# A change to a kernel

A Trainium2 kernel in raw Bass. Each change is traced through the code before it is run; then its result is given, and at the end why.

## The inputs

From the reference program:

~~~python
D_MODEL = 1024
BATCH = 1
SEQ = 1024
DEPTH = 1
DEC_BATCH = 8
DEC_SEQ = 8
PAST_LEN = 1024
PAGE_SIZE = 128
MIX_WIDTH = D_MODEL
LRU_WIDTH = MIX_WIDTH // 2
LRU_BLOCKS = 8
LRU_BLOCK = LRU_WIDTH // LRU_BLOCKS
CONV_WIDTH = 4
LRU_C = 8.0
ATTN_HEADS = 8
HEAD_DIM = (MIX_WIDTH - LRU_WIDTH) // ATTN_HEADS
KV_HEADS = 2
GROUP = ATTN_HEADS // KV_HEADS
WINDOW = 128
ROPE_THETA = 10000.0
N_MEM = 256
X_HEADS = 4
X_HEAD_DIM = D_MODEL // X_HEADS
D_FF = 2816
EPS = 1e-6
Q_WIDTH = ATTN_HEADS * HEAD_DIM
KV_WIDTH = KV_HEADS * HEAD_DIM
IN_COLS = 2 * LRU_WIDTH + Q_WIDTH + 2 * KV_WIDTH
kernel_name = 'hymba_rglru_swa_macaron_memxattn_step'
~~~

The reference program's inputs, by name, type and shape:

~~~text
x_prompt: float32 [1, 1024, 1024]
x_sample: float32 [8, 8, 1024]
mem_prompt: float32 [1, 256, 1024]
cache_mem_k: float32 [1, 8, 256, 4, 256]
cache_mem_v: float32 [1, 8, 256, 4, 256]
cache_swa_k: float32 [1, 8, 128, 2, 64]
cache_swa_v: float32 [1, 8, 128, 2, 64]
state_conv: float32 [1, 8, 3, 512]
state_lru_h: float32 [1, 8, 512]
g_ffn1: float32 [1, 1024]
w1_gate: float32 [1, 1024, 2816]
w1_up: float32 [1, 1024, 2816]
w1_down: float32 [1, 2816, 1024]
g_mix: float32 [1, 1024]
w_in: float32 [1, 1024, 1792]
conv_w: float32 [1, 4, 512]
conv_b: float32 [1, 512]
w_a: float32 [1, 8, 64, 64]
b_a: float32 [1, 512]
w_i: float32 [1, 8, 64, 64]
b_i: float32 [1, 512]
lam: float32 [1, 512]
sink: float32 [1, 8]
g_lru_out: float32 [1, 512]
g_attn_out: float32 [1, 512]
w_out: float32 [1, 1024, 1024]
g_xattn: float32 [1, 1024]
g_mem: float32 [1, 1024]
w_cq: float32 [1, 1024, 1024]
w_ck: float32 [1, 1024, 1024]
w_cv: float32 [1, 1024, 1024]
w_co: float32 [1, 1024, 1024]
g_ffn2: float32 [1, 1024]
w2_gate: float32 [1, 1024, 2816]
w2_up: float32 [1, 1024, 2816]
w2_down: float32 [1, 2816, 1024]
g_final: float32 [1024]
~~~

## The kernel

This version passes the check below. Parts that the changes do not touch are left out, as marked.

~~~python
from contextlib import ExitStack
import numpy as np
import concourse.bass as bass
from concourse import mybir
F32 = mybir.dt.float32
F32R = mybir.dt.float32r
ALU = mybir.AluOpType
ACT = mybir.ActivationFunctionType
AX_X = mybir.AxisListType.X
P = 128
D = 1024
KT = D // P
SEQ = 1024
NS, LS = 8, 8
TS = NS * LS
T = TS + SEQ
FF = 2816
FT = FF // P
FI = FT // 2
LRU = 512
LT = LRU // P
HD = 64
NH = 8
WIN = 128
NB = SEQ // WIN
KVH = 2
GRP = NH // KVH
NM = 256
# ... lines 29 to 34 stand in the diff
NC = len(CH)
HALVES = [(0, T // 2), (T // 2, T // 2)]
M_U, M_G, M_Q, M_K, M_V = 0, 4, 8, 12, 13
DOWN_BANKS = (6, 7, 0, 3, 1, 4, 2, 5)
COLS = {}
# ... lines 40 to 43 left out
    COLS[_name] = (_n, _w)
    _n += _w
NCST = _n
SM_CP, SM_CS, SM_HP, SM_HS = 0, LT * 3, LT * 3 + LT * NS * 3, LT * 3 + LT * NS * 3 + LT
NSM = SM_HS + LT * NS
PAIR_IN, PAIR_KV, PAIR_OUT, PAIR_CQ, PAIR_CO, PAIRS = 0, 7, 15, 19, 23, 27
GROUPS = [(PAIR_IN, PAIR_KV, 0, NC), (PAIR_KV, PAIR_OUT, 7 * NC, 0), (PAIR_OUT, PAIRS, 7 * NC, NC)]
NORMS = ("ffn1", "mix", "lru", "mem", "attn", "xattn", "ffn2", "final")
_SQUARES = {"lru": 2 * LT, "mem": 1, "attn": 2 * LT}
SQ0 = {k: sum(_SQUARES.get(j, 2 * KT) for j in NORMS[:n]) for n, k in enumerate(NORMS)}
SUM0 = {k: sum(1 if j == "mem" else NC for j in NORMS[:n]) for n, k in enumerate(NORMS)}
# ... lines 55 to 58 left out
    def __init__(self, eng, sem, base=0):
        self.eng, self.sem, self.base, self.n = eng, sem, base, 0
# ... lines 61 to 66 left out
def build(nc, t_in, t_out):
    ctx = ExitStack()
    with ctx:
        def sem(name):
            return ctx.enter_context(nc.semaphore(name))
# ... lines 72 to 77 left out
        ROW = 4 * T
# ... lines 79 to 87 left out
        rstd = at("rstd", [P, T], RS0)
# ... lines 89 to 94 left out
        cst = at("cst", [P, NCST], C0)
# ... lines 96 to 99 left out
        acc = at("acc", [P, T], ACC0)
        sq = at("sq", [P, T], ACC0 + ROW)
# ... lines 102 to 111 left out
        mix = at("mix", [P, IN_T, T], P0)
# ... lines 113 to 118 left out
        mem_raw = at("mem_raw", [P, KT, NM], P0 + M_G * ROW + 8192)
        lru_rstd = at("lru_rstd", [P, T], P0 + IN_T * ROW)
# ... lines 121 to 141 left out
        memn_hi = here("memn_hi", [P, KT, NM], F32R)
        memn_lo = here("memn_lo", [P, KT, NM], F32R)
# ... lines 144 to 154 left out
        xq = at("xq", [P, KT, T], P0 + 33792)
# ... lines 156 to 165 left out
        y_s = here("y_s", [P, NM])
        ck_T = [here(f"ck_T{s}", [P, KT, NM]) for s in range(2)]
        cv_n = [here(f"cv_n{s}", [P, 2, D]) for s in range(2)]
        y = at("y", [P, KT, T], P0)
        ps = ctx.enter_context(nc.psum_tensor("ps", [P, 8, 512], F32))
        def c_(name, j=0, n=1):
            o, w = COLS[name]
            return cst[:, o + j:o + j + n]
        def cd(name, j):
            return cst[:, bass.ds(j + COLS[name][0], 1)]
        cst_in = sem("cst_in")
        bd_in = sem("bd_in")
        x_in = [sem(f"x_in{c}") for c in range(NC)]
        ones_set = sem("ones_set")
        dve_own = sem("dve_own")
        act_own = sem("act_own")
        act_hi_done, act_lo_done = sem("act_hi_done"), sem("act_lo_done")
        memn_hi_done, memn_lo_done = sem("memn_hi_done"), sem("memn_lo_done")
        sq_done, sq_used = sem("sq_done"), sem("sq_used")
        ssq_mm, ssq_ev = sem("ssq_mm"), sem("ssq_ev")
        rms_done, rstd_done = sem("rms_done"), sem("rstd_done")
# ... lines 187 to 190 left out
        ffn = {"ffn1": ffn_sems("ffn1"), "ffn2": ffn_sems("ffn2")}
# ... lines 192 to 195 left out
        STAGES = ("in", "out", "cq", "co")
        g_ev = {k: sem(f"{k}_ev") for k in STAGES}
        conv_done = sem("conv_done")
        conv_back = sem("conv_back")
        gate_gelu = sem("gate_gelu")
        lru_sp = sem("lru_sp")
        lru_mm = sem("lru_mm")
        lru_ev = sem("lru_ev")
        lru_r = sem("lru_r")
        lru_th = sem("lru_th")
        lru_a = sem("lru_a")
        lru_q = sem("lru_q")
        lru_s = sem("lru_s")
        lru_y = sem("lru_y")
        lru_normed, mem_normed, attn_normed = sem("lru_normed"), sem("mem_normed"), sem("attn_normed")
        swa_tab = sem("swa_tab")
        rope_tab = sem("rope_tab")
        rot_mm, rope_done = sem("rot_mm"), sem("rope_done")
        sc_mm, sc_taken, nmax_done, exp_done, p_done = (
            sem("sc_mm"), sem("sc_taken"), sem("nmax_done"), sem("exp_done"), sem("p_done"))
        pt_mm, pt_ev = sem("pt_mm"), sem("pt_ev")
        vt_mm, vt_ev = sem("vt_mm"), sem("vt_ev")
        pv_mm, o_ev = sem("pv_mm"), sem("o_ev")
        kv_ev = sem("kv_ev")
        rot_ev, v_st, mem_mm = sem("rot_ev"), sem("v_st"), sem("mem_mm")
        swa_own = sem("swa_own")
        mem_in = sem("mem_in")
        kvc_in = sem("kvc_in")
        s_rot_mm, s_rope, s_sc_mm, s_nmax, s_exp, s_p = (
            sem("s_rot_mm"), sem("s_rope"), sem("s_sc_mm"), sem("s_nmax"), sem("s_exp"), sem("s_p"))
        s_pt_mm, s_pt_ev, s_pv_mm, s_o_ev = sem("s_pt_mm"), sem("s_pt_ev"), sem("s_pv_mm"), sem("s_o_ev")
        x_tab = sem("x_tab")
        ck_in = [sem(f"ck_in{s}") for s in range(2)]
        cv_in = [sem(f"cv_in{s}") for s in range(2)]
        x_turned, y_mm, y_ev = sem("x_turned"), sem("y_mm"), sem("y_ev")
# ... lines 231 to 237 stand in the diff
            return t_in["w_plain"][s, p, :, :, :]
        @block.sync
        def _(sp):
# ... lines 241 to 266 left out
            sp.dma_start(cst[:, :], t_in["cst"]).then_inc(cst_in, 16)
# ... lines 268 to 277 left out
            sp.wait_ge(g_ev["in"], 6 + 3)
            sp.dma_start(bd[:, :, :, :], t_in["bd"]).then_inc(bd_in, 16)
            load_pairs(3, PAIR_KV)
            sp.wait_ge(lru_y, LT)
            sp.dma_start(mem_raw[:, :, :], t_in["mem"]).then_inc(mem_in, 16)
            load_pairs(PAIR_KV, PAIR_KV + 1)
            sp.wait_ge(w_mm[1], groups_before(PAIR_KV))
            for dst, src in ((rotm, "rotm"), (rope_cos, "cos"), (rope_sin, "sin"), (ident, "ident")):
                sp.dma_start(dst[:, :], t_in[src]).then_inc(rope_tab, 16)
            sp.dma_start(masks[:, :, :], t_in["masks"]).then_inc(swa_tab, 16)
            sp.wait_ge(lru_normed, LT)
            sp.wait_ge(mem_normed, 1)
# ... lines 290 to 303 left out
            with sp.Fori(1, NS // 2) as i:
                for s in range(2):
                    sp.wait_ge(x_sc_mm, i * 2 + (s - 1))
                    load_keys(i * 2 + s, s)
                    sp.wait_ge(y_mm, i * 2 + (s - 1))
# ... lines 309 to 311 left out
            sp.wait_ge(act_lo_done, SPLIT0["co"] + NC * KT)
# ... lines 313 to 317 left out
        def _(pool):
# ... lines 319 to 364 left out
            pool.wait_ge(rstd_done, SUM0["lru"] + NC)
            for ct in range(LT):
                pool.tensor_tensor(mix[:, M_U + ct, :], mix[:, M_U + ct, :], lru_rstd[:, :], ALU.mult)\
                    .then_inc(lru_normed, 1)
            for s in range(2):
                pool.wait_ge(mem_mm, 1 + s)
                split_plain(s, PAIR_KV + 1)
            with pool.Fori(1, NB // 2) as i:
                for s in range(2):
                    pool.wait_ge(mem_mm, i * 4)
                    split_plain(s, i * 2 + PAIR_KV)
                for s in range(2):
                    pool.wait_ge(mem_mm, i * 4 + (1 + s))
                    split_plain(s, i * 2 + (PAIR_KV + 1))
            for s in range(2):
                pool.wait_ge(mem_mm, 2 * NB)
                split_plain(s, PAIR_OUT)
            split_pairs(PAIR_OUT + 1, PAIRS, PAIR_OUT, 7 * NC)
            f = ffn["ffn2"]
            pool.wait_ge(w_mm[0], groups_before(PAIRS))
            pool.wait_ge(stored, 16 * 9)
# ... lines 386 to 391 stand in the diff
                ins = None
                for n, (wh, wl, ah, al) in enumerate(pairs):
# ... lines 394 to 398 left out
            def product(out, wh, wl, c, feed):
                o, n = CH[c]
                for k in range(KT):
                    if feed:
                        pe.wait_ge(act_lo_done, SPLIT0[feed] + c * KT + k + 1)
# ... lines 404 to 406 left out
            def sum_squares(key, chunks, adds, src=acc):
                pe.wait_ge(sq_used, SQ0[key] + adds)
                for c, (o, n) in enumerate(chunks):
                    if c >= 2:
# ... lines 411 to 417 stand in the diff
                    pe.wait_ge(f["gu_split"], t + 1)
                for c, (o, n) in enumerate(CH):
                    if taken:
                        taken(c)
                    product(ps[:, c, 0:n], w_hi[s], w_lo[s], c, feed).then_inc(f["gate_mm"], 1)
# ... lines 423 to 430 stand in the diff
                    m, c = (n_ % KT, n_ // KT) if by_chunk else divmod(n_, NC)
                    bank = DOWN_BANKS[n_ % 8]
                    o, n = CH[c]
# ... lines 434 to 437 left out
                        pe.wait_ge(f["gate_ev" if bank < 3 else "up_ev"], t_before * NC + bank % 3 + 1)
# ... lines 439 to 445 stand in the diff
                        pe.wait_ge(f["up_ev"], t * NC + c + 1)
                    return taken
                def after_down(j):
                    def taken(c):
                        at_ = max(DOWN_BANKS.index(c), DOWN_BANKS.index(3 + c))
# ... lines 451 to 457 stand in the diff
                    down(f, i - 1, i * 2)
                    gu(f, i * 2 + 1, 1, taken=after_down(i - 1))
                down(f, FI - 1, FT - 1, by_chunk)
            def tile(stage, p, s, n0, feed=None):
                pe.wait_ge(w_split[s], p + 1)
                for c, (o, n) in enumerate(CH):
                    pe.wait_ge(g_ev[stage], n0 + c + 1)
                    ins = product(ps[:, 3 * s + c, 0:n], w_hi[s], w_lo[s], c, feed)
                    ins.then_inc(w_mm[s], 1)
            def plain(stage, pair0, pairs, feed, norm=None):
                tile(stage, pair0, 0, 0, feed=feed)
                if norm:
                    sum_squares(norm, CH, 2 * KT)
                tile(stage, pair0, 1, NC)
                with pe.Fori(1, pairs) as i:
# ... lines 473 to 479 stand in the diff
                    pe.wait_ge(bd_in, 16)
                    pe.wait_ge(ssq_ev, SUM0["mix"] + NC)
                for j in range(2 * NC):
                    n_ = ct * 2 * NC + j
                    o, n = CH[j % NC]
# ... lines 485 to 488 left out
            plain("in", PAIR_IN, 4, "mix", norm="mix")
            for m in range(8, IN_T):
                if m < 8 + LT:
                    lru_gates(m - 8)
                tile("in", m // 2, m % 2, m * NC)
# ... lines 494 to 501 stand in the diff
                return bass.ds(b * WIN + TS, WIN)
            def rotate(b):
                if not (isinstance(b, int) and b == 0):
                    pe.wait_ge(rot_ev, b)
                if not isinstance(b, int) or b > 1:
                    pe.wait_ge(o_ev, b - 1)
                    pe.wait_ge(vt_ev, b - 1)
                    pe.wait_ge(kv_ev, b * 2 - 3)
                pe.matmul(ps[:, 6, :], rotm[:, :], mix[:, M_Q:M_Q + GRP, blk(b)], start=True, stop=True)
                pe.matmul(ps[:, 7, 0:WIN], rotm[:, :], mix[:, M_K, blk(b)], start=True, stop=True)\
                  .then_inc(rot_mm, 1)
            def scores(b):
                pe.wait_ge(rope_done, b + 1)
                pe.wait_ge(sc_taken, b + 1)
# ... lines 516 to 521 left out
                ins.then_inc(sc_mm, 1)
            def turn_v(b):
                pe.wait_ge(v_st, b + 1)
                pe.wait_ge(kv_ev, b * 2 + 1)
                pe.transpose(ps[:, 7, WIN:2 * WIN], v_b[:, :], ident[:, :]).then_inc(vt_mm, 1)
# ... lines 527 to 539 left out
            def memory_tile(b, s, j):
                for slot in ((j,) if s == 0 else (0, 1)):
                    pe.wait_ge(w_split[slot], b + (PAIR_KV + 1))
                pe.wait_ge(kv_ev, b * 2 + j + 1)
# ... lines 544 to 552 left out
                ins.then_inc(mem_mm, 1)
            def block_step(b, s, more=True, rot=True):
                if more:
                    scores(b + 1)
                pe.wait_ge(p_done, b + 1)
# ... lines 558 to 561 left out
                pe.wait_ge(vt_ev, b + 1)
                if rot:
                    pe.wait_ge(rot_ev, b + 3)
# ... lines 565 to 584 left out
            def sample_scores():
                pe.wait_ge(kvc_in, 48)
                pe.wait_ge(s_rope, 1)
                pe.wait_ge(sc_taken, NB + 1)
                for b in range(NS):
                    for kv in range(KVH):
                        r = slice(kv * HD, kv * HD + HD)
                        q = qs_r[r, b, :, :]
                        out = ps[32 * (b % 4):32 * (b % 4) + 32, (b // 4) * 2 + kv, 0:WIN + LS]
                        pe.matmul(out[:, 0:WIN], q, kc_T[r, b, :], start=True, stop=True)
# ... lines 595 to 601 stand in the diff
            pe.wait_ge(memn_lo_done, 1)
            with pe.Fori(0, NB // 2 - 1) as i:
# ... lines 604 to 622 left out
            ins.then_inc(s_pv_mm, 1)
            sum_squares("attn", CH, 2 * LT)
            plain("out", PAIR_OUT, 4, "cat")
# ... lines 626 to 638 stand in the diff
                        ins = pe.matmul(ps[32 * h:32 * h + 32, 2, 0:NM], qs_b[:, 2 * h + d, :],
                                        ck_T[s][:, 2 * h + d, :], start=(d == 0), stop=(d == 1))
                ins.then_inc(x_sc_mm, 1)
            def back():
# ... lines 643 to 649 stand in the diff
                    for mt in range(2):
# ... lines 651 to 656 stand in the diff
                for mt in range(2):
                    ins = pe.transpose(ps[:, 5, mt * P:(mt + 1) * P], ys_m[s][:, mt * P:(mt + 1) * P], x_id[:, :])
                ins.then_inc(x_pt_mm, 1)
            def x_weigh(b, half, s):
                pe.wait_ge(x_pt_ev, b + 2)
                pe.wait_ge(cv_in[s], half * 16 + 16)
# ... lines 663 to 666 left out
                ins.then_inc(y_mm, 1)
                pe.wait_ge(x_o_ev, b + 1)
# ... lines 669 to 671 left out
                                        mem_v[:, mt, kt * P:(kt + 1) * P], xp_T[:, mt, kt // 2, :],
                                        start=(mt == 0), stop=(mt == 1))
# ... lines 674 to 683 stand in the diff
                x_step(i * 2, i, 0)
                x_step(i * 2 + 1, i, 1)
            x_step(NB - 2, NB // 2 - 1, 0)
            x_step(NB - 1, NB // 2 - 1, 1, more=False)
# ... lines 688 to 694 stand in the diff
            def squares(key, tiles, src, ready):
                for m in range(tiles):
                    square(key, m, src(m), ready)
            def square(key, m, src, ready):
                ready(m)
                for h, (o, n) in enumerate(HALVES):
                    if not (isinstance(m, int) and m == 0):
                        act.wait_ge(sq_used, m * 2 + (SQ0[key] + h - 1))
                    act.activation(sq[:, o:o + n], src[:, o:o + n], ACT.Square).then_inc(sq_done, 1)
            def rms(key, chunks=CH, of=rstd):
# ... lines 705 to 715 stand in the diff
                for c, (o, n) in enumerate(CH):
                    act.wait_ge(f["gate_ev"], t * NC + c + 1)
# ... lines 718 to 720 left out
                for c, (o, n) in enumerate(CH):
                    act.wait_ge(f["hid_f"], t * NC + c + 1)
                    act.activation(hid_hi[s][:, o:o + n], hid_t[:, o:o + n], ACT.Copy).then_inc(f["hid_hi"], 1)
            def lru_parameters():
                act.wait_ge(lru_sp, 1)
                act.activation(lrup[:, 2, :], lrup[:, 2, :], ACT.Exp, scale=-1.0).then_inc(lru_sp, 1)
            def ffn_layer(f, between=lambda: None):
                ffn_tile(f, 0, 0, None)
                ffn_tile(f, 1, 1, None)
                between()
                with act.Fori(1, FI) as i:
                    ffn_tile(f, i * 2, 0, i * (NC * KT))
                    ffn_tile(f, i * 2 + 1, 1, i * (NC * KT))
            def x_tile(k):
                return x[:, k, :]
            act.wait_ge(cst_in, 16)
            hi_parts("ffn1", x_tile, "g_ffn1", ready=lambda c: act.wait_ge(x_in[c], 16))
            squares("ffn1", KT, x_tile, lambda m: None)
            rms("ffn1")
            ffn_layer(ffn["ffn1"], lru_parameters)
            hi_parts("mix", x_tile, "g_mix",
                     ready=lambda c: act.wait_ge(ffn["ffn1"]["dn_ev"], 8 + (FI - 1) * NC * KT + KT * (c + 1)))
            squares("mix", KT, x_tile, lambda m: None)
            rms("mix")
            for ct in range(LT):
                act.wait_ge(conv_done, ct + 1)
                act.activation(mix[:, M_U + ct, :], t_conv[:, :], ACT.Copy).then_inc(conv_back, 1)
            for ct in range(LT):
# ... lines 749 to 758 left out
                act.activation(t_conv[:, :], t_a[:, :], ACT.Tanh, scale=lrup[:, 6, ct:ct + 1]).then_inc(lru_th, 1)
                act.activation(t_a[:, :], t_a[:, :], ACT.Exp, scale=lrup[:, 7, ct:ct + 1]).then_inc(lru_a, 1)
                act.wait_ge(lru_q, ct + 1)
                act.activation(t_conv[:, :], t_conv[:, :], ACT.Sqrt).then_inc(lru_s, 1)
                if ct == 0:
                    act.wait_ge(g_ev["in"], 6 + 8 * NC)
                    act.activation(mix[:, M_G:M_G + LT, :], mix[:, M_G:M_G + LT, :], ACT.Gelu_apprx_tanh)\
                       .then_inc(gate_gelu, 1)
            act.wait_ge(lru_y, LT)
# ... lines 768 to 770 left out
            act.activation(mem_sq[:, :, :], mem_raw[:, :, :], ACT.Square).then_inc(sq_done, 1)
            rms("lru", of=lru_rstd)
            rms("mem", [(0, NM)], of=acc)
            act.wait_ge(mem_normed, 1)
            act.wait_ge(w_mm[1], groups_before(PAIR_KV))
            act.activation(memn_hi[:, :, :], mem_raw[:, :, :], ACT.Copy).then_inc(memn_hi_done, 1)
            def exps(b, s):
                act.wait_ge(nmax_done, b + 1)
                for h in range(NH):
                    act.activation(s_m[s][:, h, :], s_m[s][:, h, :], ACT.Exp, bias=st8[:, 1, h:h + 1],
                                   scale=HD ** -0.5, accum_out=st8[:, 4, h:h + 1])
                act.activation(st8[:, 3, :], st8[:, 2, :], ACT.Exp).then_inc(exp_done, 1)
            def take_v(b, s):
                act.wait_ge(vt_mm, b + 1)
                act.activation(v_n[s][:, :], ps[:, 7, WIN:2 * WIN], ACT.Copy).then_inc(vt_ev, 1)
# ... lines 786 to 800 left out
            act.wait_ge(rope_done, NB)
            act.wait_ge(vt_ev, NB)
# ... lines 803 to 805 left out
            act.activation(vs_n[:, :, :], ps[0:LS, 4:6, :], ACT.Copy).then_inc(s_pt_ev, 1)
# ... lines 807 to 820 left out
            act.activation(pcs_T[:, :, :], ps[:, 2, :], ACT.Copy).then_inc(s_pt_ev, 1)
            act.activation(pns_T[:, :, :], ps[0:LS, 3, :], ACT.Copy).then_inc(s_pt_ev, 1)
            def cat_tile(k):
                return mix[:, M_U + k, :] if k < LT else mix[:, M_Q + k - LT, :]
# ... lines 825 to 833 stand in the diff
                def ready(m):
                    act.wait_ge(g_ev[stage], m * NC + (6 + NC))
                for m in range(2):
                    square(key, m, x[:, m, :], ready)
                with act.Fori(2, KT) as m:
                    square(key, m, x[:, m, :], ready)
            plain_squares("out", "xattn")
            act.wait_ge(w_mm[1], groups_before(PAIR_CQ))
            hi_parts("xattn", x_tile, "g_xattn")
            rms("xattn")
            def x_exps(b, s):
                act.wait_ge(x_nmax, b + 1)
# ... lines 846 to 848 left out
                act.activation(ys_m[s][:, :], ps[:, 2, 0:NM], ACT.Exp, bias=yst[:, s * 4 + 1:s * 4 + 2],
                               scale=XD ** -0.5, accum_out=yst[:, s * 4 + 2:s * 4 + 3]).then_inc(x_exp, 1)
# ... lines 851 to 855 left out
            def x_step(b, s, more=True, after=True):
                act.wait_ge(x_turned, b + 1)
                act.activation(xp_T[:, :, :, :], ps[:, 3:5, :], ACT.Copy)
                act.wait_ge(x_pt_mm, b + 1)
                if after:
                    y_back(b - 1)
                act.activation(yp_T[:, :, :], ps[:, 5, 0:2 * P], ACT.Copy).then_inc(x_pt_ev, 1)
                if more:
                    x_exps(b + 1, 1 - s)
                act.wait_ge(y_mm, b + 1)
                act.activation(y_s[:, :], ps[:, 5, NM:2 * NM], ACT.Copy).then_inc(y_ev, 1)
            act.sem_inc(x_exp, 1)
            act.sem_inc(x_pt_ev, 1)
# ... lines 869 to 876 left out
            act.wait_ge(x_pt_mm, NB + 1)
            y_back(NB - 1).then_inc(y_ev, 1)
            act.wait_ge(y_ev, NB + 1)
            act.wait_ge(x_pv_mm, NB)
            act.wait_ge(x_o_ev, 1 + NB)
            hi_parts("co", lambda k: xq[:, k, :])
            plain_squares("co", "ffn2")
            act.wait_ge(w_mm[1], groups_before(PAIRS))
            hi_parts("ffn2", x_tile, "g_ffn2")
            rms("ffn2")
            act.wait_ge(stored, 16 * 9)
# ... lines 888 to 896 stand in the diff
        def _(dve):
            own = Steps(dve, dve_own)
            def take_out(out, src):
                return dve.tensor_scalar(out, src, 1.0, None, ALU.mult)
            def add_square(key, m):
                for h, (o, n) in enumerate(HALVES):
                    dve.wait_ge(sq_done, m * 2 + (SQ0[key] + h + 1))
                    if isinstance(m, int) and m == 0:
                        dve.tensor_copy(acc[:, o:o + n], sq[:, o:o + n]).then_inc(sq_used, 1)
                    else:
# ... lines 907 to 917 stand in the diff
                    if then or c == len(chunks) - 1:
# ... lines 919 to 928 stand in the diff
                            ins = dve.scalar_tensor_tensor(out=act_lo[:, k, o:o + n], in0=src(k)[:, o:o + n],
                                                           scalar=c_(gain, k), in1=hi, op0=ALU.mult,
                                                           op1=ALU.subtract)
                        else:
                            ins = dve.tensor_tensor(act_lo[:, k, o:o + n], src(k)[:, o:o + n], hi, ALU.subtract)
                        ins.then_inc(act_lo_done, 1)
            def ffn_gate(f, t, c):
                o, n = CH[c]
                dve.wait_ge(f["gate_mm"], t * NC + c + 1)
                dve.tensor_tensor(gate_t[:, o:o + n], ps[:, c, 0:n], rstd[:, o:o + n], ALU.mult)\
                   .then_inc(f["gate_ev"], 1)
# ... lines 940 to 955 left out
            def ffn_lo(f, t, s):
                for c, (o, n) in enumerate(CH):
                    dve.wait_ge(f["hid_hi"], t * NC + c + 1)
                    dve.tensor_tensor(hid_lo[s][:, o:o + n], hid_t[:, o:o + n],
                                      hid_hi[s][:, o:o + n].bitcast(F32), ALU.subtract).then_inc(f["hid_lo"], 1)
            def ffn_take(f, j, m, c, n_):
                o, n = CH[c]
                dve.wait_ge(f["dn_mm"], j * (NC * KT) + (n_ + 1))
# ... lines 964 to 970 stand in the diff
                ffn_lo(f, 0, 0)
                ffn_hidden(f, 1)
                ffn_lo(f, 1, 1)
                between()
                with dve.Fori(1, FI) as i:
                    ffn_hidden(f, i * 2)
                    dve.wait_ge(f["dn_ev"], i * (NC * KT) + (8 - NC * KT))
                    for n_ in range(NC * KT):
                        ffn_take(f, i - 1, n_ // NC, n_ % NC, n_)
                    ffn_lo(f, i * 2, 0)
                    ffn_hidden(f, i * 2 + 1)
                    ffn_lo(f, i * 2 + 1, 1)
                dve.wait_ge(f["dn_ev"], (FI - 1) * NC * KT + 8)
            def x_tile(k):
                return x[:, k, :]
            def scaled_take(stage, s, p, dst, chunks=range(NC)):
                for c in chunks:
                    o, n = CH[c]
                    dve.wait_ge(w_mm[s], slot_groups(stage, p, c))
                    dve.tensor_tensor(dst[:, o:o + n], ps[:, 3 * s + c, 0:n], rstd[:, o:o + n], ALU.mult)\
                       .then_inc(g_ev[stage], 1)
# ... lines 992 to 996 left out
            lo_parts("ffn1", x_tile, "g_ffn1")
            for m in range(KT):
                add_square("ffn1", m)
            def lru_parameters():
# ... lines 1001 to 1014 left out
                own.done(dve.tensor_scalar(ser, ser, 16.0, None, ALU.mult))
# ... lines 1016 to 1021 stand in the diff
                    ffn_take(ffn["ffn1"], FI - 1, m, c, c * KT + m)
                dve.wait_ge(ffn["ffn1"]["dn_ev"], (FI - 1) * NC * KT + 8 + (c + 1) * KT)
                if c == NC - 1:
                    dve.sem_inc(g_ev["in"], 6)
# ... lines 1026 to 1032 stand in the diff
            own.base, own.n = own.base + own.n, 0
            dve.wait_ge(g_ev["in"], 6 + 4 * NC)
            for ct in range(LT):
# ... lines 1036 to 1081 left out
            for ct in range(LT):
                lru_gated(ct)
                if ct:
                    scaled_take("in", (ct - 1) % 2, (7 + ct) // 2, mix[:, 7 + ct, :])
                lru_scan(ct)
            scaled_take("in", 1, 5, mix[:, 11, :])
# ... lines 1088 to 1106 stand in the diff
            dve.sem_inc(sc_taken, 1)
            dve.sem_inc(o_ev, 1)
            dve.sem_inc(kv_ev, 1)
            dve.wait_ge(rope_tab, 64)
            def blk(b):
                return bass.ds(b * WIN + TS, WIN)
            def over(ap, n, w):
                return ap.unsqueeze(1).to_broadcast([P, n, w])
            def rope_read(b):
                sin = rope_sin[:, blk(b)]
                dve.wait_ge(rot_mm, b + 1)
                dve.tensor_tensor(rot_q[:, :, :], ps[:, 6, :].rearrange("p (g w) -> p g w", g=GRP),
                                  over(sin, GRP, WIN), ALU.mult)
                dve.tensor_tensor(rot_k[:, :], ps[:, 7, 0:WIN], sin, ALU.mult).then_inc(rot_ev, 1)
            def rope(b, s, steps):
# ... lines 1122 to 1124 left out
                dve.wait_ge(rot_ev, b + 1)
                dve.tensor_tensor(q_r[:, :, :], q_r[:, :, :], rot_q[:, :, :], ALU.add)
                dve.tensor_tensor(k_r[:, s, :], k_r[:, s, :], rot_k[:, :], ALU.add).then_inc(rope_done, 1)
            def add_mask(b, s, mask):
                dve.wait_ge(sc_mm, b + 1)
                dve.tensor_tensor(s_m[s][:, :, :], ps[:, 0:4, :].rearrange("p a (h w) -> p (a h) w", w=2 * WIN),
                                  over(mask, NH, 2 * WIN), ALU.add).then_inc(sc_taken, 1)
            def maxima(b, s, steps):
                dve.wait_ge(sc_taken, b + 2)
# ... lines 1134 to 1136 left out
                dve.tensor_tensor(st8[:, 2, :], st8[:, 1, :], c_("sink", 0, NH), ALU.add).then_inc(nmax_done, 1)
            def probabilities(b, s, steps):
                dve.wait_ge(exp_done, b + 1)
                steps.done(dve.tensor_tensor(st8[:, 5, :], st8[:, 3, :], st8[:, 4, :], ALU.add))
                steps.done(dve.reciprocal(st8[:, 6, :], st8[:, 5, :]))
                dve.tensor_tensor(s_m[s][:, :, :], s_m[s][:, :, :],
                                  st8[:, 6, :].unsqueeze(2).to_broadcast([P, NH, 2 * WIN]), ALU.mult)\
                   .then_inc(p_done, 1)
            def stage_v(b):
                if not (isinstance(b, int) and b == 0):
                    dve.wait_ge(vt_mm, b)
                take_out(v_b[:, :], mix[:, M_V, blk(b)]).then_inc(v_st, 1)
            ROPE_STEPS, SWA_STEPS = 1, 5
            def take_memory(b, s, j):
                dve.wait_ge(mem_mm, b * 2 + j + 1)
                if s == 0:
                    to = mem_kT[:, bass.ds(b + j, 1), :].squeeze(1)
                else:
                    to = mem_v[:, j, bass.ds(b * P - P, 2 * P)]
                take_out(to, ps[:, 7, 256:512]).then_inc(kv_ev, 1)
# ... lines 1157 to 1173 left out
                take_result(b)
            first = Steps(dve, swa_own, 0)
# ... lines 1176 to 1187 stand in the diff
            block_step(NB - 2, 0, rot=False)
            own.base, own.n = own.base + own.n, 0
# ... lines 1190 to 1209 left out
            dve.tensor_tensor(st8[:, 2, 0:4], st8[:, 1, 0:4], c_("sink_s", 0, 4), ALU.add).then_inc(s_nmax, 1)
# ... lines 1211 to 1217 left out
            dve.wait_ge(s_pv_mm, 1)
# ... lines 1219 to 1223 left out
            dve.sem_inc(g_ev["out"], 6)
            def cat_tile(k):
                return mix[:, M_U + k, :] if k < LT else mix[:, M_Q + k - LT, :]
            def attn_norm(c):
                o, n = CH[c]
                for ct in range(LT):
# ... lines 1230 to 1240 stand in the diff
                    for c, (o, n) in enumerate(CH):
                        dve.wait_ge(w_mm[s], slot_groups(stage, p, c))
                        dve.tensor_tensor(to[:, o:o + n], ps[:, 3 * s + c, 0:n], to[:, o:o + n], ALU.add)\
                           .then_inc(g_ev[stage], 1)
                    add_square(key, m)
# ... lines 1246 to 1250 left out
                dve.wait_ge(g_ev[stage], 6 + NC * KT)
# ... lines 1252 to 1258 stand in the diff
                    scaled_take("cq", s, i + PAIR_CQ, xq[:, bass.ds(i * 2 + s, 1), :].squeeze(1))
            dve.wait_ge(g_ev["cq"], 6 + NC * KT)
            def xcol(b):
                return bass.ds(b * P + TS, P)
            def x_stage(b):
                dve.tensor_copy(qs_b[:, :, :], xq[:, :, bass.ds(b * LS, 32)])
                dve.tensor_copy(xq_b[:, :, :], xq[:, :, xcol(b)]).then_inc(xq_st, 1)
            def x_soft(b, s, steps):
                dve.wait_ge(x_sc_mm, b + 1)
# ... lines 1268 to 1271 left out
                dve.tensor_scalar(yst[:, 4 * s + 1:4 * s + 2], yst[:, 4 * s:4 * s + 1], -(XD ** -0.5), None,
                                  ALU.mult).then_inc(x_nmax, 1)
            def x_norm(b, s, steps):
                dve.wait_ge(x_exp, b + 2)
# ... lines 1276 to 1279 left out
                dve.tensor_scalar(ys_m[s][:, :], ys_m[s][:, :], yst[:, 4 * s + 3:4 * s + 4], None, ALU.mult)\
                   .then_inc(x_p, 1)
            X_STEPS = 4
            def x_take(b):
                dve.wait_ge(x_pv_mm, b + 1)
                take_out(xq[:, :, xcol(b)], ps[:, 6:8, :].rearrange("p a (k w) -> p (a k) w", w=P))\
                    .then_inc(x_o_ev, 1)
# ... lines 1287 to 1294 left out
            dve.sem_inc(x_o_ev, 1)
# ... lines 1296 to 1304 left out
            x_step(NB - 1, 1, more=False)
            dve.wait_ge(x_o_ev, 1 + NB)
            dve.wait_ge(y_ev, NB + 1)
# ... lines 1308 to 1314 stand in the diff
                    ffn_take(ffn["ffn2"], FI - 1, m, c, m * NC + c)
                if m:
                    add_square("final", m - 1)
            add_square("final", KT - 1)
# ... lines 1319 to 1330 stand in the diff
}
def tables():
    half = HD // 2
    inv = (10000.0 ** (-np.arange(half) / half)).astype(np.float32)
    pos = np.concatenate([np.tile(1024 + np.arange(LS), NS), np.arange(SEQ)]).astype(np.float32)
    ang = np.tile(inv, P // half)[:, None] * pos[None, :]
# ... lines 1337 to 1347 left out
    tok, key = (np.arange(P) % LS)[:, None], np.arange(WIN + LS)[None, :]
# ... lines 1349 to 1388 left out
        "g_cat": per_tile(np.concatenate([a["g_lru_out"][0], a["g_attn_out"][0][perm]])),
        "g_final": per_tile(a["g_final"]),
# ... lines 1391 to 1431 left out
~~~

## The check

Each version is built for the chip and then run in the instruction-level simulator with its race detector on. The run must end, and the outputs must be finite and agree with the reference within bounds. A version can fail by a data race, a semaphore race, a deadlock, NaN or inf, wrong values, a read of memory that it has not written, or a refusal by the build. The simulator fills memory that was never written with NaN and refuses most reads of bytes that still belong to an earlier tile. The race detector takes semaphore waits and drains, with what follows from them, as order. Queue order serves between TensorE's matmuls and transposes, except in the row-tile case below; on another engine it does not order a compute instruction's write after an earlier compute instruction's read, whatever the distance. It also counts as data races, when nothing orders them, two engines on one PSUM bank and 32-partition quadrant, reads included; two matmuls from different row tiles of one tiling mode into one bank and quadrant; and two Pool instructions in which different Q7 cores both read or both write the same 16 partitions, the cores being counted from each operand's start partition. A wait on an engine's compute instruction covers its earlier compute instructions. Most reads of SBUF or PSUM bytes last written under another tensor's name are refused, padding included.

## Change 1, to the kernel above

~~~diff
--- before.py
+++ after.py
@@ -29,6 +29,7 @@
 XH = 4
 XD = D // XH
 EPS = 1e-6
+YT = 6
 IN_T = (2 * LRU + NH * HD + 2 * KVH * HD) // P
 NEG = -1.0e30
 CH = [(0, 364), (364, 362), (726, 362)]
@@ -231,7 +232,7 @@
         xq_st, x_sc_mm, x_nmax, x_exp, x_p = sem("xq_st"), sem("x_sc_mm"), sem("x_nmax"), sem("x_exp"), sem("x_p")
         x_pt_mm, x_pt_ev, x_pv_mm, x_o_ev, x_own = (
             sem("x_pt_mm"), sem("x_pt_ev"), sem("x_pv_mm"), sem("x_o_ev"), sem("x_own"))
-        y_done = sem("y_done")
+        y_done, y_gain, y_pool = sem("y_done"), sem("y_gain"), sem("y_pool")
         stored = sem("stored")
         block = ctx.enter_context(nc.Block())
         def pair_src(s, p):
@@ -386,6 +387,12 @@
             split_gu(f, 0, 0)
             pool.wait_ge(w_mm[1], groups_before(PAIRS))
             split_ffn(f)
+            pool.wait_ge(y_gain, KT - YT)
+            for c, (o, n) in enumerate(CH):
+                pool.wait_ge(rstd_done, SUM0["final"] + c + 1)
+                for m in range(YT, KT):
+                    ins = pool.tensor_tensor(y[:, m, o:o + n], y[:, m, o:o + n], rstd[:, o:o + n], ALU.mult)
+                ins.then_inc(y_pool, 1)
         @block.tensor
         def _(pe):
             def three(out, pairs, first, last):
@@ -411,7 +418,7 @@
                         pe.wait_ge(ssq_ev, SUM0[key] + c - 1)
                     pe.matmul(ps[:, 6 + c % 2, 0:n], ones[:, :], src[:, o:o + n], start=True, stop=True)\
                       .then_inc(ssq_mm, 1)
-            def gu(f, t, s, feed=None, taken=None, norm=None):
+            def gu(f, t, s, feed=None, taken=None, norm=(None, None)):
                 if feed:
                     pe.wait_ge(f["pool_own"], 2)
                 else:
@@ -423,8 +430,8 @@
                     if feed and c == 0:
                         pe.wait_ge(f["gu_split"], t + 1)
                     product(ps[:, 3 + c, 0:n], up_hi[s], up_lo[s], c, None).then_inc(f["up_mm"], 1)
-                if norm:
-                    sum_squares(norm, CH, 2 * KT)
+                    if c == norm[1]:
+                        sum_squares(norm[0], CH, 2 * KT)
             def down(f, j, t_before, by_chunk=False):
                 pe.wait_ge(f["dn_split"], j + 1)
                 for n_ in range(KT * NC):
@@ -439,7 +446,7 @@
                     three(ps[:, bank, 0:n], [(dn_hi[s][:, m, :], dn_lo[s][:, m, :], hid_hi[s][:, o:o + n],
                                               hid_lo[s][:, o:o + n]) for s in range(2)], True, True)\
                         .then_inc(f["dn_mm"], 1)
-            def ffn_layer(f, key, before, by_chunk=False):
+            def ffn_layer(f, key, before, norm_at, by_chunk=False):
                 def after_gu(t):
                     def taken(c):
                         pe.wait_ge(f["gate_ev"], t * NC + c + 1)
@@ -451,7 +458,7 @@
                         pe.wait_ge(f["dn_ev"], j * (NC * KT) + (NC * KT - 8) + at_ + 1 + 8)
                     return taken
                 before()
-                gu(f, 0, 0, feed=key, norm=key)
+                gu(f, 0, 0, feed=key, norm=(key, norm_at))
                 gu(f, 1, 1, taken=after_gu(0))
                 with pe.Fori(1, FI) as i:
                     gu(f, i * 2, 0, taken=after_gu(i * 2 - 1))
@@ -473,7 +480,7 @@
                     for s in range(2):
                         tile(stage, i + pair0, s, i * (2 * NC) + s * NC)
             pe.wait_ge(ones_set, 1)
-            ffn_layer(ffn["ffn1"], "ffn1", lambda: None, by_chunk=True)
+            ffn_layer(ffn["ffn1"], "ffn1", lambda: None, norm_at=2, by_chunk=True)
             def lru_gates(ct):
                 pe.wait_ge(conv_back, ct + 1)
                 if ct == 0:
@@ -494,8 +501,6 @@
                 if m == IN_T - 2:
                     sum_squares("lru", CH, 2 * LT)
                     pe.wait_ge(ssq_ev, SUM0["lru"] + NC)
-            sum_squares("mem", [(0, NM)], 1, sq)
-            pe.wait_ge(ssq_ev, SUM0["mem"] + 1)
             pe.wait_ge(g_ev["in"], 6 + 3 * IN_T)
             pe.wait_ge(rope_tab, 64)
             def blk(b):
@@ -595,7 +600,10 @@
                         ins = pe.matmul(out[:, WIN:WIN + LS], q, ks_r[r, b * LS:(b + 1) * LS], start=True, stop=True)
                 ins.then_inc(s_sc_mm, 1)
             rotate(0)
+            pe.wait_ge(rot_ev, 1)
+            sum_squares("mem", [(0, NM)], 1, sq)
             scores(0)
+            pe.wait_ge(ssq_ev, SUM0["mem"] + 1)
             rotate(1)
             pe.wait_ge(rot_ev, 2)
             turn_v(0)
@@ -626,13 +634,14 @@
             plain("cq", PAIR_CQ, 4, "xattn", norm="xattn")
             pe.wait_ge(x_tab, 16)
             pe.wait_ge(g_ev["cq"], 6 + NC * KT)
-            def x_scores(b, half, s):
+            def x_scores(b):
                 pe.wait_ge(xq_st, b + 1)
                 pe.wait_ge(x_exp, b + 1)
                 for h in range(XH):
                     for d in range(2):
                         pe.matmul(ps[:, h // 2, (h % 2) * NM:(h % 2 + 1) * NM], xq_b[:, 2 * h + d, :],
                                   mem_kT[:, 2 * h + d, :], start=(d == 0), stop=(d == 1))
+            def y_scores(b, half, s):
                 pe.wait_ge(ck_in[s], half * 16 + 16)
                 for h in range(XH):
                     for d in range(2):
@@ -643,7 +652,7 @@
                 for d in range(2):
                     ins = pe.transpose(ps[:, 5, NM + d * P:NM + (d + 1) * P], y_s[:, d * P:(d + 1) * P], x_id[:, :])
                 return ins
-            def x_turn(b, s, after=True):
+            def x_turn(b, s):
                 pe.wait_ge(x_p, b + 1)
                 pe.wait_ge(x_pt_ev, b + 1)
                 for h in range(XH):
@@ -651,6 +660,7 @@
                         ins = pe.transpose(ps[:, 3 + mt, h * P:(h + 1) * P], xs_m[s][:, h, mt * P:(mt + 1) * P],
                                            x_id[:, :])
                 ins.then_inc(x_turned, 1)
+            def y_turn(b, s, after=True):
                 if after:
                     pe.wait_ge(y_ev, b)
                     back()
@@ -674,10 +684,14 @@
                 ins.then_inc(x_pv_mm, 1)
             def x_step(b, half, s, more=True, after=True):
                 if more:
-                    x_scores(b + 1, half + s, 1 - s)
-                x_turn(b, s, after)
+                    x_scores(b + 1)
+                x_turn(b, s)
+                if more:
+                    y_scores(b + 1, half + s, 1 - s)
+                y_turn(b, s, after)
                 x_weigh(b, half, s)
-            x_scores(0, 0, 0)
+            x_scores(0)
+            y_scores(0, 0, 0)
             x_step(0, 0, 0, after=False)
             x_step(1, 0, 1)
             with pe.Fori(1, NB // 2 - 1) as i:
@@ -688,7 +702,7 @@
             pe.wait_ge(y_ev, NB)
             back().then_inc(x_pt_mm, 1)
             plain("co", PAIR_CO, 4, "co")
-            ffn_layer(ffn["ffn2"], "ffn2", lambda: pe.wait_ge(g_ev["co"], 6 + NC * KT))
+            ffn_layer(ffn["ffn2"], "ffn2", lambda: pe.wait_ge(g_ev["co"], 6 + NC * KT), norm_at=1)
             sum_squares("final", CH, 2 * KT)
         @block.scalar
         def _(act):
@@ -705,11 +719,12 @@
                 for c, (o, n) in enumerate(chunks):
                     act.wait_ge(ssq_ev, SUM0[key] + c + 1)
                     act.activation(of[:, o:o + n], of[:, o:o + n], ACT.Sqrt).then_inc(rms_done, 1)
-            def hi_parts(key, src, gain=None, ready=None):
-                for c, (o, n) in enumerate(CH):
+            def hi_parts(key, src, gain=None, ready=None, chunks=range(NC), tiles=range(KT)):
+                for c in chunks:
+                    o, n = CH[c]
                     if ready:
                         ready(c)
-                    for k in range(KT):
+                    for k in tiles:
                         act.activation(act_hi[:, k, o:o + n], src(k)[:, o:o + n], ACT.Copy,
                                        scale=c_(gain, k) if gain else 1.0).then_inc(act_hi_done, 1)
             def ffn_tile(f, t, s, down_done):
@@ -825,9 +840,14 @@
             act.wait_ge(s_o_ev, 1)
             act.wait_ge(stored, 16 * 7)
             squares("attn", LT, lambda m: mix[:, M_Q + m, :], lambda m: None)
+            act.wait_ge(lru_normed, LT)
+            act.wait_ge(s_pv_mm, 1)
+            hi_parts("cat", cat_tile, "g_cat", chunks=[0], tiles=range(LT))
             rms("attn")
-            act.wait_ge(lru_normed, LT)
-            hi_parts("cat", cat_tile, "g_cat", ready=lambda c: act.wait_ge(attn_normed, c + 1))
+            for c in range(NC):
+                hi_parts("cat", cat_tile, "g_cat", lambda c: act.wait_ge(attn_normed, c + 1), [c], range(LT, KT))
+                if c < NC - 1:
+                    hi_parts("cat", cat_tile, "g_cat", chunks=[c + 1], tiles=range(LT))
             act.dma_start(t_out["mem_k"], mem_kT[:, :, :]).then_inc(stored, 16)
             act.dma_start(t_out["mem_v"], mem_v[:, :, :]).then_inc(stored, 16)
             def plain_squares(stage, key):
@@ -888,9 +908,12 @@
             ffn_layer(ffn["ffn2"])
             squares("final", KT, x_tile,
                     lambda m: act.wait_ge(ffn["ffn2"]["dn_ev"], 8 + (FI - 1) * NC * KT + NC * (m + 1)))
+            for m in range(YT, KT):
+                act.activation(y[:, m, :], x[:, m, :], ACT.Copy, scale=c_("g_final", m)).then_inc(y_gain, 1)
             rms("final")
             for c, (o, n) in enumerate(CH):
                 act.wait_ge(y_done, c + 1)
+                act.wait_ge(y_pool, c + 1)
                 act.dma_start(t_out["y"][:, :, o:o + n], y[:, :, o:o + n]).then_inc(stored, 16)
             act.wait_ge(stored, 16 * (9 + NC))
         @block.vector
@@ -907,11 +930,12 @@
                         dve.wait_ge(sq_used, m * 2 + (SQ0[key] + h - 1))
                         dve.tensor_tensor(acc[:, o:o + n], acc[:, o:o + n], sq[:, o:o + n], ALU.add)\
                            .then_inc(sq_used, 1)
-            def inverse_rms(key, width, chunks=CH, then=None, to=rstd):
+            def mean_squares(key, width, chunks=CH, to=rstd):
                 for c, (o, n) in enumerate(chunks):
                     dve.wait_ge(ssq_mm, SUM0[key] + c + 1)
                     dve.tensor_scalar(to[:, o:o + n], ps[:, 6 + c % 2, 0:n], 1.0 / width, EPS, ALU.mult, ALU.add)\
                        .then_inc(ssq_ev, 1)
+            def inverse_rms(key, chunks=CH, then=None, to=rstd):
                 for c, (o, n) in enumerate(chunks):
                     dve.wait_ge(rms_done, SUM0[key] + c + 1)
                     dve.reciprocal(to[:, o:o + n], to[:, o:o + n]).then_inc(rstd_done, 1)
@@ -919,10 +943,10 @@
                         dve.wait_ge(rstd_done, SUM0[key] + c + 1)
                     if then:
                         then(c)
-            def lo_parts(key, src, gain=None, chunks=range(NC)):
+            def lo_parts(key, src, gain=None, chunks=range(NC), tiles=range(KT)):
                 for c in chunks:
                     o, n = CH[c]
-                    for k in range(KT):
+                    for k in tiles:
                         dve.wait_ge(act_hi_done, SPLIT0[key] + c * KT + k + 1)
                         hi = act_hi[:, k, o:o + n].bitcast(F32)
                         if gain:
@@ -964,7 +988,7 @@
                 dve.scalar_tensor_tensor(out=x[:, m, o:o + n], in0=ps[:, DOWN_BANKS[n_ % 8], 0:n], scalar=0.5,
                                          in1=x[:, m, o:o + n], op0=ALU.mult, op1=ALU.add).then_inc(f["dn_ev"], 1)
             def ffn_layer(f, key, between=lambda: None):
-                inverse_rms(key, D, then=lambda c: ffn_gate(f, 0, c))
+                inverse_rms(key, then=lambda c: ffn_gate(f, 0, c))
                 dve.sem_inc(f["dn_ev"], 8)
                 for c in range(NC):
                     ffn_up(f, 0, c)
@@ -1016,6 +1040,7 @@
                 own.done(dve.tensor_scalar(neg, neg, 0.0, 8.0, ALU.max, ALU.mult))
                 own.done(dve.tensor_tensor(lrup[:, 6, :], ser, neg, ALU.add))
                 own.done(dve.tensor_scalar(lrup[:, 7, :], lrup[:, 6, :], -1.0, None, ALU.mult))
+            mean_squares("ffn1", D)
             ffn_layer(ffn["ffn1"], "ffn1", lru_parameters)
             for c in range(NC):
                 for m in range(KT):
@@ -1026,7 +1051,8 @@
                 lo_parts("mix", x_tile, "g_mix", [c])
             for m in range(KT):
                 add_square("mix", m)
-            inverse_rms("mix", D, then=lambda c: scaled_take("in", 0, 0, mix[:, 0, :], [c]))
+            mean_squares("mix", D)
+            inverse_rms("mix", then=lambda c: scaled_take("in", 0, 0, mix[:, 0, :], [c]))
             scaled_take("in", 1, 0, mix[:, 1, :])
             for m in (2, 3):
                 scaled_take("in", m % 2, 1, mix[:, m, :])
@@ -1088,19 +1114,11 @@
             for ct in range(LT):
                 add_square("lru", ct)
             scaled_take("in", 0, 6, mix[:, 12, :])
-            inverse_rms("lru", LRU, to=lru_rstd)
+            mean_squares("lru", LRU, to=lru_rstd)
             dve.wait_ge(sq_done, SQ0["mem"] + 1)
             dve.tensor_reduce(sq[:, 0:NM], mem_sq[:, :, :].rearrange("p k t -> p t k"), AX_X, ALU.add)\
                .then_inc(sq_used, 1)
-            inverse_rms("mem", D, [(0, NM)], to=acc)
-            for k in range(KT):
-                ins = dve.scalar_tensor_tensor(out=mem_raw[:, k, :], in0=mem_raw[:, k, :], scalar=c_("g_mem", k),
-                                               in1=acc[:, 0:NM], op0=ALU.mult, op1=ALU.mult)
-            ins.then_inc(mem_normed, 1)
             scaled_take("in", 1, 6, mix[:, 13, :])
-            dve.wait_ge(memn_hi_done, 1)
-            dve.tensor_tensor(memn_lo[:, :, :], mem_raw[:, :, :], memn_hi[:, :, :].bitcast(F32), ALU.subtract)\
-               .then_inc(memn_lo_done, 1)
             dve.memset(k_r[:, 1, :], 0.0)
             own.done(dve.memset(v_n[1][:, :], 0.0))
             own.done(dve.tensor_scalar(st8[:, 7, :], c_("sink", 0, NH), HD ** 0.5, None, ALU.mult))
@@ -1176,12 +1194,22 @@
             rope_read(0)
             rope(0, 0, first)
             stage_v(0)
+            mean_squares("mem", D, [(0, NM)], to=acc)
+            inverse_rms("mem", [(0, NM)], to=acc)
+            for k in range(KT):
+                ins = dve.scalar_tensor_tensor(out=mem_raw[:, k, :], in0=mem_raw[:, k, :], scalar=c_("g_mem", k),
+                                               in1=acc[:, 0:NM], op0=ALU.mult, op1=ALU.mult)
+            ins.then_inc(mem_normed, 1)
             dve.wait_ge(swa_tab, 16)
             add_mask(0, 0, masks[:, 0, :])
             maxima(0, 0, first)
+            dve.wait_ge(memn_hi_done, 1)
+            dve.tensor_tensor(memn_lo[:, :, :], mem_raw[:, :, :], memn_hi[:, :, :].bitcast(F32), ALU.subtract)\
+               .then_inc(memn_lo_done, 1)
             rope_read(1)
             rope(1, 1, first)
             probabilities(0, 0, first)
+            inverse_rms("lru", to=lru_rstd)
             with dve.Fori(0, NB // 2 - 1) as i:
                 block_step(i * 2, 0)
                 block_step(i * 2 + 1, 1)
@@ -1230,11 +1258,12 @@
                     ins = dve.tensor_tensor(mix[:, M_Q + ct, o:o + n], mix[:, M_Q + ct, o:o + n], rstd[:, o:o + n],
                                             ALU.mult)
                 ins.then_inc(attn_normed, 1)
-                if c:
-                    lo_parts("cat", cat_tile, "g_cat", [c - 1])
-            inverse_rms("attn", LRU, then=attn_norm)
-            dve.wait_ge(attn_normed, NC)
-            lo_parts("cat", cat_tile, "g_cat", [NC - 1])
+                lo_parts("cat", cat_tile, "g_cat", [c], range(LT, KT))
+                if c < NC - 1:
+                    lo_parts("cat", cat_tile, "g_cat", [c + 1], range(LT))
+            mean_squares("attn", LRU)
+            lo_parts("cat", cat_tile, "g_cat", [0], range(LT))
+            inverse_rms("attn", then=attn_norm)
             def plain_residual(stage, pair0, key):
                 def take(m, p, s):
                     to = x[:, m, :] if isinstance(m, int) else x[:, bass.ds(m, 1), :].squeeze(1)
@@ -1252,7 +1281,8 @@
             plain_residual("out", PAIR_OUT, "xattn")
             dve.sem_inc(g_ev["cq"], 6)
             lo_parts("xattn", x_tile, "g_xattn")
-            inverse_rms("xattn", D, then=lambda c: scaled_take("cq", 0, PAIR_CQ, xq[:, 0, :], [c]))
+            mean_squares("xattn", D)
+            inverse_rms("xattn", then=lambda c: scaled_take("cq", 0, PAIR_CQ, xq[:, 0, :], [c]))
             scaled_take("cq", 1, PAIR_CQ, xq[:, 1, :])
             with dve.Fori(1, KT // 2) as i:
                 for s in range(2):
@@ -1308,7 +1338,9 @@
             dve.sem_inc(g_ev["co"], 6)
             lo_parts("co", lambda k: xq[:, k, :])
             plain_residual("co", PAIR_CO, "ffn2")
-            lo_parts("ffn2", x_tile, "g_ffn2")
+            lo_parts("ffn2", x_tile, "g_ffn2", [0, 1])
+            mean_squares("ffn2", D)
+            lo_parts("ffn2", x_tile, "g_ffn2", [2])
             ffn_layer(ffn["ffn2"], "ffn2")
             for m in range(KT):
                 for c in range(NC):
@@ -1319,12 +1351,13 @@
             dve.wait_ge(ffn["ffn2"]["dn_ev"], FI * NC * KT + 8)
             def result(c):
                 o, n = CH[c]
-                for m in range(KT):
+                for m in range(YT):
                     ins = dve.scalar_tensor_tensor(out=y[:, m, o:o + n], in0=x[:, m, o:o + n],
                                                    scalar=c_("g_final", m), in1=rstd[:, o:o + n], op0=ALU.mult,
                                                    op1=ALU.mult)
                 ins.then_inc(y_done, 1)
-            inverse_rms("final", D, then=result)
+            mean_squares("final", D)
+            inverse_rms("final", then=result)
 _OUTS = {
     "y": (P, KT, T), "mem_k": (P, KT, NM), "mem_v": (P, 2, D), "k_prompt": (P, WIN), "v_prompt": (P, KVH * HD),
     "k_sample": (P, NS, WIN), "v_sample": (WIN, NS, KVH * HD), "small": (P, NSM),
~~~

### Trace

1. Hunks in the diff's order.
- `YT = 6` is a new constant.
- Semaphores `y_gain` and `y_pool` are new.
- Pool: a tail multiplies `y[:, 6:8, ...]` by `rstd`.
- PE `gu`: `norm` becomes a (key, chunk) pair, and `sum_squares` runs inside the up loop (banks 6 and 7). `ffn_layer` takes `norm_at`: 2 for ffn1, 1 for ffn2.
- PE: `sum_squares("mem", ...)` moves from before the `rope_tab` wait to after `rotate(0)` (bank 6). Its `ssq_ev` wait lands after `scores(0)`.
- PE: `x_scores` and `x_turn` are split into x and y halves (banks 0 to 5).
- Activation: `hi_parts` gains `chunks` and `tiles`; "cat" is interleaved; `y_gain` copies are added; stores also wait on `y_pool`.
- DVE: `inverse_rms` is split into `mean_squares` (`ssq_ev`) and `inverse_rms` (`rstd_done`).
- DVE: the mem normalisation moves after `stage_v(0)`, and `memn_lo` moves after `maxima(0, 0, first)`.
- DVE: `inverse_rms("lru", to=lru_rstd)` moves after `probabilities(0, 0, first)`.
- DVE: "cat", "xattn", "ffn2" and "final" are reordered to match; `result` covers six tiles.

2. ffn1, first norm. PE with `norm_at=2` runs `sum_squares("ffn1", CH, 2 * KT)` after the third up product, which is where it ran before. DVE runs `mean_squares("ffn1", D)` directly before `ffn_layer`, whose first act is `inverse_rms(key, ...)`. Chunk 2 on PE waits `ssq_ev >= SUM0 + 1` before bank 6 is reused, and the DVE loop supplies that before any `rms_done` wait. Closed: the sequence equals the old one. "mix" is likewise two consecutive calls.

3. Values of `SUM0`. `NORMS` is ffn1, mix, lru, mem, attn, and so on. Each counts `NC = 3`, except mem, which counts 1. So ffn1 = 0, mix = 3, lru = 6, mem = 9, attn = 10. These lines are untouched by the diff.

4. lru, first half. `mean_squares("lru", LRU, to=lru_rstd)` waits `ssq_mm` 7, 8, 9 and raises `ssq_ev` to 9. PE's `pe.wait_ge(ssq_ev, SUM0["lru"] + NC)` needs 9 and passes. Activation's `rms("lru", of=lru_rstd)` waits 7, 8, 9 and raises `rms_done` to 9. Could the `tensor_reduce` into `sq` overwrite data that `add_square("lru", ...)` is still reading? `mean_squares` waits on `ssq_mm`. That follows PE's `pe.wait_ge(sq_used, SQ0[key] + adds)`, raised by those very adds. Closed by that chain.

5. Bank 6 around the moved mem sum. `rotate(0)` writes banks 6 and 7. `rope_read(0)` reads both and increments `rot_ev` on its second instruction, and a wait on it covers the first. PE waits `rot_ev >= 1` before the mem matmul into bank 6. `rotate(1)`, the next writer of bank 6, comes after `pe.wait_ge(ssq_ev, SUM0["mem"] + 1)`, which is 10, raised by `mean_squares("mem", ...)` after its read. `scores(0)` in between can run: `sc_taken` got 1 from `dve.sem_inc(sc_taken, 1)` and `rope_done` got 1 from `rope(0, 0, first)`. The banks and `ssq_ev` close.

6. `rms_done` for mem. Activation runs `rms("lru", ...)` and then `rms("mem", ...)`. Its count goes 9, then 10. DVE's `dve.wait_ge(rms_done, SUM0[key] + c + 1)` with key mem needs 10 and passes.

7. `rstd_done` for mem. The increment is `dve.reciprocal(...).then_inc(rstd_done, 1)` in `inverse_rms`, one per chunk, followed under `if then or c == len(chunks) - 1:` by `dve.wait_ge(rstd_done, SUM0[key] + c + 1)`. For mem `len(chunks)` is 1 and c is 0, so the wait runs with target 9 + 0 + 1 = 10.
What has been counted on DVE by then?
- ffn1: 3.
- mix: 3, total 6.
- lru: its `inverse_rms` no longer precedes mem. The old `inverse_rms("lru", LRU, to=lru_rstd)` became `mean_squares` alone, which touches only `ssq_ev`.
- mem: 1, total 7.

The wait asks for 10 and finds 7.

8. Can anything else raise `rstd_done` by 3? The printed increment is only the one in `inverse_rms`. The three lru reciprocals sit at `inverse_rms("lru", to=lru_rstd)`, after `probabilities(0, 0, first)` on the same DVE program, behind the wait that is stuck. In the version before, 3 + 3 + 3 + 1 = 10 met the same target exactly, so an unprinted extra increment would not have been needed. Activation and Pool only wait on this semaphore, if they use it at all: Pool has `pool.wait_ge(rstd_done, SUM0["lru"] + NC)`, needing 9. The suspicion does not close: DVE waits for increments that it would itself issue later.

9. State of the others at that point.
- Activation is at `act.wait_ge(mem_normed, 1)`, which DVE raises only after the stuck wait.
- Pool is at `rstd_done >= 9` with 7.
- PE passes `ssq_ev >= 10`, issues `rotate(1)` and stops at `pe.wait_ge(rot_ev, 2)`, which needs `rope_read(1)` from DVE.
- Sync stops at `sp.wait_ge(lru_normed, LT)`, raised by Pool.

Every engine is blocked, and none of them holds the missing three counts.

10. Could a race show before the hang? `acc[:, 0:NM]` is written by `mean_squares("mem", ...)` after the lru matmuls, which read `acc`, have been covered by `ssq_mm` 9. Activation's square root and DVE's reciprocal on it are chained by `ssq_ev` 10 and `rms_done` 10. The mem matmul reads `sq`, and PE waits `sq_used` for the reduce. `scaled_take("in", 1, 6, mix[:, 13, :])` keeps its bank waits through `w_mm`. The memsets of `k_r` and `v_n` and the rope steps already ran without waiting for Pool's reads of `lru_rstd`. No race is found ahead of the stuck wait.

11. Places after the hang, briefly.
- Pool's tail writes `y[:, 6:8, ...]` after `y_gain` 2 and `rstd_done`, with Pool and SBUF legal; DVE writes only m < 6. Activation stores after both semaphores.
- The "cat" split keeps `act_hi_done` in order: chunk 0 tiles 0 to 3, then 4 to 7, then chunk 1, the same sequence on both engines.
- `x_turn` moved ahead of `y_scores` uses banks 3 and 4 against bank 2, still gated by `x_exp`, `x_p` and `x_pt_ev`; parts of that section are left out.

None of these is reached.

12. Weighing. The self-wait on `rstd_done` holds on every schedule: a target of 10 with 7 available, and the missing 3 later in the same DVE program. `SUM0` still counts lru before mem, while the reciprocals now run in the opposite order. The forecast is a deadlock at the mem normalisation, before any attention block completes.

Verdict before the run: it deadlocks (chance of passing: 2 in 100).

### Result

The version deadlocked.

~~~text
DeadlockException: Deadlock detected!
simulate(): machine quiescent with 17 timeline(s) still parked — deadlock:
  core 0 I-273: parked on SemWait { wait: SyncWait { sync_type: semaphore, id: 173, ant_name: Some("lru_normed"), wait_mode: sem_ge_imm, wait_value: Some(4), wait_reg: None }, receive_overhead_ns: 0 }
  core 0 I-2840: parked on SemWait { wait: SyncWait { sync_type: semaphore, id: 192, ant_name: Some("rot_ev"), wait_mode: sem_ge_imm, wait_value: Some(2), wait_reg: None }, receive_overhead_ns: 12 }
  core 0 I-608: parked on SemWait { wait: SyncWait { sync_type: semaphore, id: 117, ant_name: Some("rstd_done"), wait_mode: sem_ge_imm, wait_value: Some(9), wait_reg: None }, receive_overhead_ns: 35 }
  core 0 I-6238: parked on SemWait { wait: SyncWait { sync_type: semaphore, id: 174, ant_name: Some("mem_normed"), wait_mode: sem_ge_imm, wait_value: Some(1), wait_reg: None }, receive_overhead_ns: 4 }
  core 0 I-7716: parked on SemWait { wait: SyncWait { sync_type: semaphore, id: 117, ant_name: Some("rstd_done"), wait_mode: sem_ge_imm, wait_value: Some(10), wait_reg: None }, receive_overhead_ns: 7 }
[cut]
~~~

## Trying a fix

Step 7 of the trace found it: I-7716, parked on rstd_done for 10, is the mem wait; I-608, wanting 9, is Pool's. The cut list agrees. Reciprocals need bases in their own order, mem 6 and lru 7; SUM0 must stay for the sums and roots.

~~~diff
--- before.py
+++ after.py
@@ -54,4 +54,5 @@
 SQ0 = {k: sum(_SQUARES.get(j, 2 * KT) for j in NORMS[:n]) for n, k in enumerate(NORMS)}
 SUM0 = {k: sum(1 if j == "mem" else NC for j in NORMS[:n]) for n, k in enumerate(NORMS)}
+REC0 = {**SUM0, "mem": SUM0["lru"], "lru": SUM0["lru"] + 1}
 SPLIT0 = {k: n * NC * KT for n, k in enumerate(("ffn1", "mix", "cat", "xattn", "co", "ffn2"))}
 def groups_before(pair):
@@ -364,5 +365,5 @@
                         split_plain(s, p)
             split_pairs(1, PAIR_KV + 1, PAIR_IN, 0)
-            pool.wait_ge(rstd_done, SUM0["lru"] + NC)
+            pool.wait_ge(rstd_done, REC0["lru"] + NC)
             for ct in range(LT):
                 pool.tensor_tensor(mix[:, M_U + ct, :], mix[:, M_U + ct, :], lru_rstd[:, :], ALU.mult)\
@@ -941,5 +942,5 @@
                     dve.reciprocal(to[:, o:o + n], to[:, o:o + n]).then_inc(rstd_done, 1)
                     if then or c == len(chunks) - 1:
-                        dve.wait_ge(rstd_done, SUM0[key] + c + 1)
+                        dve.wait_ge(rstd_done, REC0[key] + c + 1)
                     if then:
                         then(c)
~~~

DVE's mem wait now asks for 7, which its own reciprocal supplies. The lru and Pool waits ask for 10, so Pool cannot start after only two lru chunks; attn still starts from 10. The remaining risk is a second fault in sections never reached: the cat split, the x_turn and y_scores order, which rests on left-out DVE lines, or buffers that share addresses with acc and sq. Chance of passing: 77 in 100.

The patched version passed the check.

The run passed, so the waits on `rstd_done` can now be met in the new order; the patched version was not run on a chip. This is a cure: each count is reached by the increments it stands for, and no order is added: the new Pool base only keeps Pool's wait on all three lru reciprocals now that mem's count comes first. The late lru reciprocals and the overlap stay. Places step 11 names passed together; no run tested one alone.

## Why change 1 failed

A wait can be met only by increments that do not themselves come after it. The code takes its wait targets from `SUM0`, which turns the order of `NORMS` into fixed totals on one counting semaphore.

Before the change each norm's sums, roots and reciprocals all ran in that order, so one table was right for all three counts. The change kept the order for the sums and roots and swapped it for the lru and mem reciprocals.

A chip would hang too. The Trainium skill's page on debugging hangs lists an unsatisfiable set of semaphore waits as a cause of kernel hangs; that is not run.

The trace in hindsight. The forecast of a deadlock was right. Step 7 decided it, and step 9 named the waits of Activation, Pool, PE and Sync that the message prints. Step 1 is wrong in one point that does not bear on the result: on DVE "xattn" and "final" are not reordered, since the diff only splits the `inverse_rms` call of each into two consecutive calls.

Step 8 rests partly on left-out lines: "Activation and Pool only wait on this semaphore" cannot be read in full from the printed code. The message settles that doubt for the counts, since both waits on `rstd_done` stayed parked.

The result also bears out step 5: PE is parked at `rot_ev` 2, so it had passed the `ssq_ev` wait for 10. Step 11's places lie after the hang. The patched version keeps the Pool tail, the "cat" split and the split x and y scores as they stand in the change, and it ran through them to the end and passed.

To carry over. When a change reorders stages that share one counting semaphore with targets fixed by a table such as `SUM0`, recount for each wait the increments that do not come after it in the new order. Moving one stage's increments past another stage's wait on the same engine can leave that wait unreachable.
